# A change to a kernel

A Trainium2 kernel in raw Bass. Each change is traced through the code before it is run; then its result is given, and at the end why.

## The inputs

From the reference program:

~~~python
D_MODEL = 1024
BATCH = 1
SEQ = 256
DEPTH = 2
RET_WIDTH = D_MODEL // 2
RET_HEAD_DIM = 64
RET_HEADS = RET_WIDTH // RET_HEAD_DIM
DIFF_WIDTH = D_MODEL - RET_WIDTH
DIFF_HEAD_DIM = 64
DIFF_V_DIM = 2 * DIFF_HEAD_DIM
DIFF_HEADS = DIFF_WIDTH // DIFF_V_DIM
MIX_WIDTH = RET_WIDTH + DIFF_WIDTH
D_IN_PROJ = 4 * RET_WIDTH + 3 * DIFF_WIDTH
D_FF = -(-8 * D_MODEL // (3 * 256)) * 256
CHUNK = 128
Q_BLOCK = 128
EPS = 1e-6
CHUNK_2 = 64
HEAD_DIM = 64
NORM_EPS = 1e-6
A_HEADS = 4
A_W = A_HEADS * HEAD_DIM
A_LEFT_CHUNKS = 8
A_MAX_REL = 128
B_HEADS = 4
B_Q_LORA = 256
B_KV_LORA = 128
B_NOPE = 64
B_ROPE = 32
B_V = 64
ROPE_THETA = 10000.0
C_HEADS = 4
C_W = C_HEADS * HEAD_DIM
FORGET_BIAS_MEAN = 3.0
CONV_CH = 256
CONV_K = 31
N_BRANCH = 4
BRANCH_W = 256
D_FF_2 = 4 * D_MODEL
IN_SPLITS = (A_W, A_W, A_W,
             B_Q_LORA, B_KV_LORA, B_ROPE,
             C_W, C_W, C_W, C_HEADS,
             CONV_CH, CONV_CH)
IN_COLS = sum(IN_SPLITS)
_drawn_inputs = setup_inputs
def setup_inputs(seed=0):
    out = dict(first_inputs(seed))
    for name, value in second_inputs(seed + 1).items():
        if name != "x":
            out[name + "_2"] = value
    return out
def setup_inputs(seed=0):
    import zlib
    import numpy as np
    out = dict(_drawn_inputs(seed))
    spreads = {}
    factors = {'ret_norm_g': 4.038,
     'dq_norm_g': 3.789,
     'dk_norm_g': 3.652,
     'diff_norm_g': 3.439,
     'b_gate_2': 8.0,
     'rel_bias_2': 4.692,
     'g_q_lat_2': 8.0,
     'g_kv_lat_2': 7.835,
     'b_dw_2': 4.753,
     'g_conv_ln_2': 3.383,
     'b_conv_ln_2': 8.0}
    for name, (base, spread) in spreads.items():
        noise = np.random.default_rng([zlib.crc32(name.encode()), seed]).standard_normal(out[name].shape)
        drawn = base * np.exp(spread * noise) if base else spread * noise
        out[name] = __import__('jax').numpy.asarray(drawn.astype(out[name].dtype))
    for name, factor in factors.items():
        out[name] = (out[name] * factor).astype(out[name].dtype)
    return out
~~~

## The kernel

This version passes the check below. Parts that the changes do not touch are left out, as marked.

~~~python
from contextlib import ExitStack
import numpy as np
import concourse.bass as bass
from concourse import mybir
F32 = mybir.dt.float32
F32R = mybir.dt.float32r
I32 = mybir.dt.int32
ALU = mybir.AluOpType
ACT = mybir.ActivationFunctionType
AX = mybir.AxisListType
P = 128
SEQ = 256
R = SEQ // P
D = 1024
KT = D // P
DEPTH = 2
EPS = 1e-6
NB = 512
RING = 4
AHEAD = 3
FILLS = (4, 2, 2)
LINE = 512
RETW, HD = 512, 64
RH = RETW // HD
DH, DVD = 4, 128
# ... lines 26 to 31 stand in the diff
    0, 256, 512, 768, 1024, 1152, 1184, 1440, 1696, 1952, 1956, 2212)
NBR, BW = 4, 256
FF2 = 4096
TAPS = 31
BQD = 96
CAD = 66
MASKED = -1e30
KTS1 = [4] * 14 + [4] * 4 + [4] * 22 + [4, 4, 4, 4, 4, 2] * 2
# ... lines 40 to 46 stand in the diff
OUT_OF = (0, 0, 1, 0)
PRODUCTS = ("G0", "U0", "U1", "G1", "B0", "G2", "B1", "G3", "B2", "G4", "B3", "G5", "B4", "G6", "B5", "B6", "G7", "B7")
KTS2 = [4] * 2 * len(COLS2)
for name in PRODUCTS:
    KTS2 += {"G": [4, 4], "B": [2]}.get(name[0], [1 if name == "U1" else 2])
KTS2 += [4] * (4 + 16 + 16)
assert len(KTS2) % RING == 0
# ... lines 54 to 58 left out
C_ID, C_INV, C_NEG, C_LI, C_OML, C_POS, C_VEC, C_ROWS, C_HEAD = 0, 128, 144, 176, 178, 180, 182, 222, 350
C_TRI, C_DF, C_DB, C_DA, C_MCH, C_MCA, C_ONE = 384, 512, 1024, 1536, 2048, 2432, 2816
C_W = 2816 + 128
C_UP, C_LOW = C_DF, C_DF + SEQ
G_Q, G_K, G_D, G_R, G_LQ, G_LK, G_W = 72, 74, 76, 78, 80, 84, 88
# ... lines 64 to 76 left out
    for at, unit in ((C_MCH, 64), (C_MCA, 1)):
# ... lines 78 to 89 left out
S_X, S_XM, S_XR = 0, 4, 6
S_Q, S_QR = 8, 40
S_NM, S_RS, S_RC = 72, 80, 88
# ... lines 93 to 100 left out
B_DF, B_DB, B_FB = 0, 16, 32
B_W = 40
class Place:
    def __init__(self, e):
        self.e, self.base, self.k = e, {}, {}
    def now(self, name):
        return self.base.get(name, 0) + self.k.get(name, 0)
    def next(self, name, n=1):
        self.k[name] = self.k.get(name, 0) + n
        return self.now(name)
# ... lines 111 to 122 left out
    def layers(self, per, short=()):
        for l in range(DEPTH):
            k = dict(self.k)
            yield l
            grown = {x: self.k[x] - k.get(x, 0) for x in self.k if self.k[x] != k.get(x, 0)}
            left_out = dict(short) if l == DEPTH - 1 else {}
            due = {x: y - left_out.get(x, 0) for x, y in per.items() if y != left_out.get(x, 0)}
            assert grown == due, (self.e, grown, due)
def bcast(row, at, n):
    return bass.AP(row.tensor, at, [[0, P], [1, n]])
def build(nc, t, out):
    with ExitStack() as ctx:
        def sb(name, shape, dt=F32):
            return ctx.enter_context(nc.sbuf_tensor(name, shape, dt))
        def sem(name):
            return ctx.enter_context(nc.semaphore(name))
# ... lines 139 to 148 left out
        hT_hi, hT_lo = hT[:, 0], hT[:, 1]
        cst = sb("cst", [P, C_W])
        small = cst[:, C_VEC:C_VEC + B_W]
        gcols = sb("gcols", [P, G_W])
        ccols = sb("ccols", [P, DEPTH * 65])
# ... lines 154 to 162 left out
        def over(name, shape, kb, dt=F32):
            n = 4
            for s in shape[1:]:
                n *= s
# ... lines 167 to 172 stand in the diff
        decay01 = over("decay01", [P, 2, 2 * SEQ], 36)
        ret_p = over("ret_p", [P, 2, R * SEQ], 40)
        soft1 = over("soft1", [P, 2, 2, R * SEQ], 44)
# ... lines 176 to 228 left out
        acc, turn, score = [bank[0:2], bank[2:4]], bank[4:6], bank[6:8]
# ... lines 230 to 247 left out
        acc_free = sem("acc_free")
        turned = sem("turned")
        turn_hi = sem("turn_hi")
        turn_free = sem("turn_free")
        scores = sem("scores")
# ... lines 253 to 255 left out
        scaled = sem("scaled")
# ... lines 257 to 260 left out
        squares = sem("squares")
# ... lines 262 to 264 left out
        act_done = sem("act_done")
# ... lines 266 to 271 left out
        act_job = sem("act_job")
# ... lines 273 to 275 left out
        pool_step = sem("pool_step")
        held = sem("held")
        layer_in = sem("layer_in")
# ... lines 279 to 284 stand in the diff
        row_added = sem("row_added")
        row_squares = sem("row_squares")
        gfin_in = sem("gfin_in")
# ... lines 288 to 292 left out
        def hold(e):
            e.sem_inc(held, 1)
        def rows_of(r):
            return slice(r * P, (r + 1) * P)
# ... lines 297 to 299 left out
        def _(sp):
# ... lines 301 to 389 left out
            sp.wait_ge(acc_free, 2 + DEPTH * BLOCKS1 + DEPTH * BLOCKS2 - 1)
# ... lines 391 to 398 left out
        def _(pe):
            q = Place(pe)
            pe.sem_inc(slab_used, RING)
            def open_block():
                pe.wait_ge(acc_free, q.next("blk"))
                return acc[(q.index("blk") - 1) % 2]
            def read_out(blk):
                pe.wait_ge(acc_free, blk + 2)
            def slab_product(a, hi, lo, kts, cols, first, last, between=None):
                pe.wait_ge(lo_ready, q.next("slab") + RING)
                s = (q.index("slab") - 1) % RING
                for j, kt in enumerate(kts):
                    for r in range(R):
                        begin, end = first and j == 0, last and j == len(kts) - 1
# ... lines 413 to 432 left out
            def half_product(a, s, js, kts, first=False, last=False):
                for j, kt in zip(js, kts):
                    for r in range(R):
                        begin, end = first and j == js[0], last and j == js[1]
# ... lines 437 to 444 left out
            def turn_group(pieces, skip=0):
# ... lines 446 to 450 left out
                tr.then_inc(turned, 1 + skip)
# ... lines 452 to 455 left out
            def turn_model(src, groups, skip=0):
                for g in groups:
                    turn_group([(src[:, r, kt * P:(kt + 1) * P], (kt % 2) * SEQ + r * P)
                                for kt in (2 * g, 2 * g + 1) for r in range(R)], skip if g == groups[-1] else 0)
            def turn_x(b, skip=0):
                turn_model(x, (2 * b, 2 * b + 1), skip)
            def turn_added(skip=0):
                read_out(q.now("blk") - 1)
                turn_x(0, skip)
            def at_half(work):
                return lambda j: work() if j == 1 else None
            def first_block(product, cols=NB):
# ... lines 468 to 471 left out
                    turn_x(1)
                product(a, hT_hi, hT_lo, range(0, 4), cols, True, False, at_half(turn_rest))
# ... lines 474 to 488 stand in the diff
                turn_rest()
                a.append(open_block())
                product(a[1], hT_hi, hT_lo, range(0, 4), NB, True, False)
                all_turned()
                for b in range(2):
                    product(a[b], hT_hi, hT_lo, range(4, 8), NB, False, True)
            def turn_pair(qsrc, ksrc):
                return turn_group([(qsrc(0), 0), (qsrc(1), P), (ksrc(0), 2 * P), (ksrc(1), 3 * P)])
            def score_bank():
                pe.wait_ge(scores_out, q.next("scores"))
                return score[(q.index("scores") - 1) % 2]
# ... lines 500 to 509 left out
            pe.wait_ge(lam_terms, 1)
            pe.matmul(score[0][:, 0:2 * DEPTH], ones[0:HD, :], lprod[0:HD, :], start=True, stop=True).then_inc(lam_sums, 1)
# ... lines 512 to 518 stand in the diff
                    for m in range(2):
                        b = score_bank()
                        pe.wait_ge(turn_free, group["diff", h] + 2)
# ... lines 522 to 524 left out
                        mm.then_inc(scores, 1)
# ... lines 526 to 541 left out
                def ret_scores(h):
# ... lines 543 to 548 left out
                    mm.then_inc(scores, 1)
# ... lines 550 to 656 left out
                for _i in q.rounds(5, dict(slab=4, blk=2, turn=2)):
# ... lines 658 to 661 left out
                for b in range(2):
                    a = open_block()
                    for n in range(6):
                        kts = range(4 * n, min(4 * n + 4, FF1 // P))
                        if (b, n) == (0, 4):
                            pe.wait_ge(turn_free, earlier + 2)
                        if (b, n) == (0, 5):
                            all_turned()
# ... lines 670 to 681 stand in the diff
                    if g < 2:
                        group[g] = turn_pair(lambda r: p_a[:, r, g * P:(g + 1) * P],
                                             lambda r: p_a[:, r, AK + g * P:AK + (g + 1) * P])
# ... lines 685 to 690 left out
                def pair_scores(h):
                    pe.wait_ge(scores_out, q.now("scores") + 2)
                    pe.wait_ge(out_free, q.now("out") + 1)
                    pe.wait_ge(turn_free, group[h // 2] + 2)
                    q.next("scores", 2)
                    for at, n, cols in ((0, 0, P), (P, 2 * P, 2 * P)):
                        at_q = slice(0, P) if n == 0 else slice(P, 2 * P)
                        for e in range(2):
# ... lines 699 to 701 left out
                            if n:
                                mm.then_inc(scores, 1)
                def head_scores(h):
                    g = h - 2
                    pe.wait_ge(scores_out, q.next("scores") + 1)
# ... lines 707 to 709 left out
                    pe.matmul(b[:, P:3 * P], s[:, P:2 * P], s[:, 2 * P:4 * P], start=True, stop=True).then_inc(scores, 1)
                def turn_probs(h):
                    pe.wait_ge(scaled, q.next("scaled"))
                    s = soft2[:, h % 2, :]
                    group["probs", h] = turn_group([(s[:, k * P:(k + 1) * P], k * P) for k in range(3)])
                def pair_values(h):
                    pe.wait_ge(turn_free, group["probs", h] + 2)
                    if h == 1:
                        pe.wait_ge(scores_out, q.now("scores") + 2)
# ... lines 719 to 760 left out
                def heads(first, end):
# ... lines 762 to 771 left out
                def side():
# ... lines 773 to 801 left out
                    pe.wait_ge(conv_out, q.next("conv"))
# ... lines 803 to 820 left out
                for name in PRODUCTS:
# ... lines 822 to 827 left out
                    else:
                        if n < 6:
                            pe.wait_ge(out_free, group["branch", n // 2] + 1)
                        else:
                            pe.wait_ge(turn_free, group["conv"] + 2)
# ... lines 833 to 863 left out
                first = [(open_block(), up_slab())]
# ... lines 865 to 869 left out
                for g in range(2):
                    pe.wait_ge(turn_free, q.now("turn") + 1 + g)
                    for opened in first:
# ... lines 873 to 875 left out
                for _i in q.rounds(UPS // 4 - 1, dict(slab=4, blk=4)):
                    for _ in range(4):
                        hidden_block()
                for b in range(2):
                    a = open_block()
                    for n in range(8):
                        if b == 0:
                            pe.wait_ge(hid_lo, q.next("hid", 2))
                        if (b, n) == (1, 7):
# ... lines 885 to 892 stand in the diff
            act.dma_start(cst[:, 0:C_HEAD], t["consts"][:, 0:C_HEAD]).then_inc(ident_in, 16)
            for kt, landed in ((0, tile_in[0]), (2, tile_in[1]), (3, slab_rest_in[0])):
                act.dma_start(w_raw[:, 0, kt, :], t["w_in"][0, kt * P:(kt + 1) * P, COLS1[0]:COLS1[0] + NB]).then_inc(landed, 16)
            act.wait_ge(ident_in, 16)
            act.activation(small[:, B_DF:B_DF + 32], small[:, B_DF:B_DF + 32], ACT.Exp).then_inc(act_done, 1)
# ... lines 898 to 908 left out
            def used(n):
                act.wait_ge(slab_used, q.next("used", n) + RING)
# ... lines 911 to 913 left out
            def read_out(blk):
                act.wait_ge(acc_free, blk + 2)
            def next_turn(skip=0):
                act.wait_ge(turned, q.next("turn") + skip)
                b = turn[(q.index("turn") - 1) % 2]
                q.next("turn", skip)
                return b
            def take_hi(dst):
                b = next_turn()
                n = dst.shape[1] * dst.shape[2]
                act.copy(dst, b[:, 0:n].rearrange("p (c n) -> p c n", n=SEQ)).then_inc(turn_hi, 1)
            def take_model(src_tiles, gain=None, skip=0):
                b = next_turn(skip)
                for j, kt in enumerate(src_tiles):
# ... lines 928 to 933 stand in the diff
                for r in range(R):
                    ins = act.activation(junk[:, :], x[:, r, b * NB:(b + 1) * NB], ACT.Square,
                                         accum_out=stat[:, S_X + 2 * b + r:S_X + 2 * b + r + 1])
                    step(ins) if r == 0 else ins.then_inc(squares, 1)
                act.wait_ge(squares, q.next("squares"))
            def take_x1(gain):
                take_model((4, 5), gain)
                take_model((6, 7), gain)
                read_out(q.now("blk"))
                square_x(1)
            def added(b, gain, n=2):
                if b == 1:
                    take_model((0, 1), gain)
                    take_model((2, 3), gain)
                used(n)
# ... lines 949 to 952 left out
            rstd = [stat[:, S_XR + r:S_XR + r + 1] for r in range(R)]
# ... lines 954 to 968 left out
            act.activation(lam[:, 0:4], score[0][:, 0:4], ACT.Exp).then_inc(act_done, 1)
# ... lines 970 to 976 left out
            for _ in range(AHEAD - 2):
                split_hi()
# ... lines 979 to 985 stand in the diff
            for l in q.layers(per1):
                ahead = iter(KTS1[AHEAD:] + KTS1[:AHEAD])
                def splits(n):
                    for _ in range(n):
                        split_hi(next(ahead))
                projection = [q.now("blk") + n for n in range(len(COLS1) + 1)]
                def take_proj(at, n, function=ACT.Copy):
                    used(n)
                    a = block_of()
                    act.wait_ge(acc_free, q.now("blk") + 1)
                    for r in range(R):
                        ins = act.activation(proj1[:, r, at:at + NB], a[r][:, :], function, scale=rstd[r])
                    ins.then_inc(acc_free, 1)
# ... lines 999 to 1004 left out
                def take_pair(j, gain=None):
# ... lines 1006 to 1009 left out
                    else:
                        hold(act)
                        act.activation(qkT1[:, j, 0:SEQ], b[:, 0:SEQ], ACT.Copy,
                                       scale=gcols[:, bass.ds(l + gain, 1)])
# ... lines 1014 to 1016 left out
                def mixed_hi(kt, gain):
                    b = next_turn()
                    hold(act)
                    act.activation(hT_hi[:, kt:kt + 2, :], b[:, :].rearrange("p (c n) -> p c n", n=SEQ), ACT.Copy,
                                   scale=gcols[:, bass.ds(l + gain, 1)]).then_inc(turn_hi, 1)
                def decays(heads):
                    for h in heads:
                        act.activation(decay[h][:, 0:SEQ], cst[:, C_LOW:C_LOW + SEQ], ACT.Exp,
                                       scale=small[:, bass.ds(l * 8 + B_DB + h, 1)])
                        act.activation(decay[h][:, SEQ:2 * SEQ], cst[:, C_UP:C_UP + SEQ], ACT.Exp,
                                       scale=small[:, bass.ds(l * 8 + B_DF + h, 1)]).then_inc(decay_arg, 1)
                def exponentials(h):
                    act.wait_ge(soft_ready, q.next("soft"))
                    for m in range(2):
                        for r in range(R):
                            n = 4 * (h % 2) + 2 * m + r
                            ins = act.activation(soft1[:, h % 2, m, r * SEQ:(r + 1) * SEQ],
                                                 soft1[:, h % 2, m, r * SEQ:(r + 1) * SEQ], ACT.Exp,
                                                 scale=HD ** -0.5, bias=stat[:, S_NM + n:S_NM + n + 1],
                                                 accum_out=stat[:, S_RS + n:S_RS + n + 1])
                    ins.then_inc(probs, 1)
                def square_outputs(at, cols):
                    act.wait_ge(turn_free, q.now("turn") + 2)
                    if at < NB:
                        act.sem_inc(outputs_in, 1)
                    act.activation(sqo[:, :, at % NB:at % NB + cols], mixed1[:, :, at:at + cols],
                                   ACT.Square).then_inc(squares, 1)
                    q.next("squares")
                def square_heads(n):
                    read_out(q.now("blk"))
                    act.activation(sq1[:, :, n * 512:(n + 1) * 512], proj1[:, :, (DQ, DK)[n]:(DQ, DK)[n] + 512],
                                   ACT.Square).then_inc(squares, 1)
                    q.next("squares")
                take_x1(l * 16)
                act.wait_ge(rstd_ready, q.next("rstd"))
# ... lines 1052 to 1096 left out
                act.wait_ge(scores_out, q.next("scores", 2 * DH + 2) + 2)
# ... lines 1098 to 1119 left out
                def gate(first=False):
# ... lines 1121 to 1124 left out
                    ins.then_inc(act_done, 1)
                splits(2)
                act.wait_ge(rstd_ready, q.next("rstd", 6))
                for i in q.rounds(5, dict(loop4, turn=2)):
                    for j in range(2):
# ... lines 1130 to 1132 left out
                        take_hi(hid1T_hi[:, bass.ds(i * 4 + 2 * j, 2), :])
# ... lines 1134 to 1139 left out
                act.activation(rope[:, :, :, :], angles[:, :, :, :], ACT.Sin)
                splits(2)
                used(6)
# ... lines 1143 to 1157 stand in the diff
                        split_hi(next(ahead))
                projection = [q.now("blk") + n for n in range(len(COLS2) + 3)]
                def ordered():
                    act.wait_ge(turn_free, q.now("turn") + 1)
                def take_block(dst, cols, scales, n):
                    used(n)
                    a = block_of()
                    act.wait_ge(acc_free, q.now("blk") + 1)
                    for r in range(R):
                        ins = act.activation(dst(r), a[r][:, 0:cols], ACT.Copy, scale=scales[r])
                    ins.then_inc(acc_free, 1)
# ... lines 1169 to 1180 left out
                def take_branch(dst):
                    act.wait_ge(heads_out, q.next("heads"))
                    act.copy(dst[:, :, :], score[1][:, :].rearrange("p (c n) -> p c n", n=SEQ)).then_inc(branch_hi, 1)
                def exponentials(h):
                    act.wait_ge(soft_ready, q.next("soft"))
# ... lines 1186 to 1191 left out
                def latents():
                    read_out(projection[4])
                    n = 0
                    for src in (p_b[:, :, QL - AV:QL - AV + 256], p_c[:, :, 0:P]):
                        for r in range(R):
# ... lines 1197 to 1199 left out
                            step(ins) if n < 4 else ins.then_inc(squares, 1)
                    q.next("squares")
                    b = next_turn()
                    for c in range(2):
                        ins = act.activation(lat_hi[:, c, :], b[:, c * SEQ:(c + 1) * SEQ], ACT.Copy,
                                             scale=ccols[:, bass.ds(l * 65 + 62 + c, 1)])
                    ins.then_inc(turn_hi, 1)
                    b = next_turn()
                    act.activation(lat_hi[:, 2, :], b[:, 0:SEQ], ACT.Copy,
                                   scale=ccols[:, bass.ds(l * 65 + 64, 1)]).then_inc(turn_hi, 1)
                def heads(first, end):
                    for h in range(first, end + 2):
# ... lines 1212 to 1225 left out
                        if h == end + 1 == 5:
                            act.wait_ge(act_job, q.next("act_job"))
                            step(act.activation(stat[:, S_A:S_A + 8], stat[:, S_A:S_A + 8], ACT.Exp))
                            act.activation(stat[:, S_A:S_A + 8], stat[:, S_A:S_A + 8], ACT.Ln,
                                           bias=1.0).then_inc(act_done, 1)
                            table_of(ACT.Tanh)
                        yield
                def side():
                    table_of(ACT.Exp)
                    read_out(projection[1])
                    act.activation(p_conv[:, :, 256:512], p_conv[:, :, 256:512], ACT.Tanh, scale=0.5).then_inc(act_done, 1)
# ... lines 1237 to 1257 left out
                    act.wait_ge(conv_in, q.next("conv"))
# ... lines 1259 to 1262 left out
                    for half in range(2):
                        for g in (2 * half, 2 * half + 1):
                            b = next_turn()
                            act.activation(hT_hi[:, 2 * g:2 * g + 2, :], b[:, :].rearrange("p (c n) -> p c n", n=SEQ),
                                           ACT.Copy, scale=0.5).then_inc(turn_hi, 1)
# ... lines 1268 to 1274 left out
                def latent_product(n):
                    if n == 0:
                        act.wait_ge(rstd_ready, q.next("rstd"))
                    dst = (lambda r: qB[:, r].rearrange("p h d -> p (h d)"), lambda r: kvB[:, r, :])[n]
                    take_block(dst, (384, 512)[n], lat[n], 1)
                def gate(u):
# ... lines 1281 to 1283 left out
                    act.activation(gate2[:, u % 2], term2[:, :, :], ACT.Tanh, scale=0.5).then_inc(act_done, 1)
# ... lines 1285 to 1297 left out
                act.wait_ge(rstd_ready, q.next("rstd"))
# ... lines 1299 to 1317 left out
                def hidden_hi(at, j):
                    act.wait_ge(hid_ready, q.next("hid"))
                    act.copy(hid2T_hi[:, bass.ds(at, 2), :], sum2[j % 2][:, :, :]).then_inc(hid_hi, 1)
                q.next("rstd", 2)
                splits(1)
                for i in q.rounds(UPS // 4, dict(loop4, blk=4, hid=4)):
# ... lines 1324 to 1327 left out
                for _ in range(UPS):
                    next(ahead)
                splits(9)
                used(8)
                block_of()
# ... lines 1333 to 1341 stand in the diff
            def square_row(r):
                act.activation(junk[:, :], x[:, r, NB:D], ACT.Square,
                               accum_out=stat[:, S_X + 2 + r:S_X + 3 + r]).then_inc(row_squares, 1)
            act.wait_ge(row_added, DEPTH)
# ... lines 1346 to 1350 left out
            act.wait_ge(rstd_ready, q.next("rstd"))
            act.activation(outrow[:, 0, :], outrow[:, 0, :], ACT.Copy, scale=rstd[0]).then_inc(out_ready, 1)
            act.wait_ge(rstd_ready, q.next("rstd"))
            act.activation(outrow[:, 1, 0:NB], outrow[:, 1, 0:NB], ACT.Copy, scale=rstd[1]).then_inc(out_ready, 1)
# ... lines 1355 to 1358 left out
        def _(dve):
            q = Place(dve)
# ... lines 1361 to 1366 stand in the diff
                ins.then_inc(dve_step, 1)
                dve.wait_ge(dve_step, q.next("step"))
# ... lines 1369 to 1373 left out
            def used(n):
                dve.wait_ge(slab_used, q.next("used", n) + RING)
# ... lines 1376 to 1378 left out
            def next_turn(skip=0):
                dve.wait_ge(turned, q.next("turn") + skip)
# ... lines 1381 to 1383 left out
            def next_hi():
                q.next("turn")
                dve.wait_ge(turn_hi, q.next("turn_hi"))
# ... lines 1387 to 1392 left out
            def lo_with_gain(lo, hi, src, gain):
                return dve.scalar_tensor_tensor(lo, src, gain, hi.bitcast(F32), ALU.mult, ALU.subtract)
            def take_model(tiles, gain, skip=0):
                b = next_hi()
                for j, kt in enumerate(tiles):
                    ins = lo_with_gain(hT_lo[:, kt, :], hT_hi[:, kt, :], b[:, j * SEQ:(j + 1) * SEQ],
# ... lines 1399 to 1404 stand in the diff
                    ins = dve.tensor_tensor(x[:, r, b * NB:(b + 1) * NB], x[:, r, b * NB:(b + 1) * NB],
                                            a[r][:, :], ALU.add)
                ins.then_inc(acc_free, 1)
            def mean(dst, src, n):
                dve.tensor_scalar(dst, src, 1.0 / n, EPS, ALU.mult, ALU.add).then_inc(mean_ready, 1)
            def mean_x():
                dve.wait_ge(squares, q.next("squares", 2))
                step(dve.tensor_tensor(stat[:, S_XM:S_XM + 2], stat[:, S_X:S_X + 2], stat[:, S_X + 2:S_X + 4], ALU.add))
                mean(stat[:, S_XM:S_XM + 2], stat[:, S_XM:S_XM + 2], D)
            def take_x1(gain):
                take_model((4, 5), gain)
                take_model((6, 7), gain)
                mean_x()
            def added(b, gain, n=2):
# ... lines 1419 to 1423 left out
            def root():
                dve.wait_ge(rstd_ready, q.next("rstd"))
            def per_head(at, r, heads, width):
                return stat[:, at + r * heads:at + (r + 1) * heads].unsqueeze(2).to_broadcast([P, heads, width])
            rstd = [stat[:, S_XR + r:S_XR + r + 1] for r in range(R)]
# ... lines 1429 to 1440 left out
            dve.tensor_copy(gcols[:, :], b[:, 0:G_W]).then_inc(turn_free, 1)
# ... lines 1442 to 1448 left out
            slab_lo(0, slice(0, 1)).then_inc(lo_ready, 1)
            take_model((0, 1), 0)
            dve.wait_ge(first_hi, 2)
            slab_lo(0, slice(1, 2)).then_inc(first_lo, 1)
            take_model((2, 3), 0)
            dve.wait_ge(first_hi, 3)
            slab_lo(0, slice(2, 3)).then_inc(first_lo, 1)
            dve.wait_ge(hi_ready, q.next("slab"))
            slab_lo(0, slice(3, 4)).then_inc(first_lo, 1)
            b = next_turn()
            dve.tensor_copy(ccols[:, :], b[:, 0:DEPTH * 65]).then_inc(turn_free, 1)
# ... lines 1460 to 1464 left out
            slab_lo(1, slice(2, 4)).then_inc(lo_ready, 1)
# ... lines 1466 to 1471 left out
            for _ in range(AHEAD - 2):
                split_lo()
            dve.wait_ge(act_done, q.next("act_done", 2))
            dve.tensor_scalar(small[:, B_DF:B_DF + 32], small[:, B_DF:B_DF + 32], -1.0, None,
                              ALU.mult).then_inc(decays_in, 1)
            step(dve.tensor_tensor(lam[:, 0:DEPTH], lam[:, 0:DEPTH], lam[:, DEPTH:2 * DEPTH], ALU.subtract))
            step(dve.tensor_tensor(lam[:, 0:DEPTH], lam[:, 0:DEPTH], cst[:, C_LI:C_LI + DEPTH], ALU.add))
# ... lines 1479 to 1485 stand in the diff
                    for _ in range(n):
                        split_lo(next(ahead))
                def soften(h):
                    for m in range(2):
                        dve.wait_ge(scores, q.next("scores"))
                        slope = 2.0 ** (-8.0 * (h + 1) / DH)
                        dve.scalar_tensor_tensor(soft1[:, h % 2, m, :], cst[:, C_DA:C_DA + R * SEQ],
                                                 -slope * HD ** 0.5, score[m][:, :], ALU.mult, ALU.add
                                                 ).then_inc(scores_out, 1)
                    dve.wait_ge(scores_out, q.now("scores") + 2)
# ... lines 1496 to 1500 left out
                def combine(h):
# ... lines 1502 to 1513 left out
                    dve.sem_inc(dve_ready, 1)
                def retain(heads):
                    for h in heads:
                        dve.wait_ge(scores, q.next("scores"))
# ... lines 1518 to 1523 left out
                def means(at, src, heads, d):
                    dve.wait_ge(squares, q.next("squares"))
# ... lines 1526 to 1540 left out
                def mixed_lo(kt, gain):
                    dve.wait_ge(turn_free, q.now("turn") + 2)
                    b = next_hi()
                    lo_with_gain(hT_lo[:, kt:kt + 2, :], hT_hi[:, kt:kt + 2, :], b[:, :].rearrange("p (c n) -> p c n", n=SEQ),
                                 gcols[:, bass.ds(l + gain, 1)]).then_inc(turn_free, 1)
# ... lines 1546 to 1586 left out
                over_rms(v, v, S_PR, DH, DVD).then_inc(dve_ready, 1)
# ... lines 1588 to 1609 left out
                def up():
                    used(2)
                    a = block_of()
                    dve.wait_ge(act_done, q.next("act_done"))
# ... lines 1614 to 1616 left out
                    ins.then_inc(acc_free, 1)
# ... lines 1618 to 1620 left out
                for i in q.rounds(5, dict(loop4, turn=2, turn_hi=2, act_done=2)):
                    for j in range(2):
# ... lines 1623 to 1625 left out
                        take_lo(hid1T_lo[:, bass.ds(i * 4 + 2 * j, 2), :], hid1T_hi[:, bass.ds(i * 4 + 2 * j, 2), :])
                for _ in range(20):
                    next(ahead)
                up()
                take_lo(hid1T_lo[:, 20:22, :], hid1T_hi[:, 20:22, :])
# ... lines 1631 to 1646 stand in the diff
                        split_lo(next(ahead))
                projection = [q.now("blk") + n for n in range(len(COLS2) + 3)]
                done = q.now("act_done")
                q.next("act_done", 2 + 2 * NBR)
# ... lines 1651 to 1653 left out
                def soften(h):
                    dve.wait_ge(scores, q.next("scores"))
                    bias = abias[:, h, :] if h < 4 else cst[:, C_MCA:C_MCA + 384] if h < 8 else cst[:, C_MCH:C_MCH + 384]
# ... lines 1657 to 1659 left out
                    dve.wait_ge(scores_out, q.now("scores") + 2)
# ... lines 1661 to 1664 left out
                def scale_probs(h):
# ... lines 1666 to 1670 left out
                    ins.then_inc(scaled, 1)
# ... lines 1672 to 1675 left out
                def latents():
                    dve.wait_ge(squares, q.next("squares"))
# ... lines 1678 to 1686 left out
                    lo_with_gain(lat_lo[:, 2, :], lat_hi[:, 2, :], b[:, 0:SEQ],
                                 ccols[:, bass.ds(l * 65 + 64, 1)]).then_inc(turn_free, 1)
                def heads(first, end):
                    for h in range(first, end + 2):
# ... lines 1691 to 1701 left out
                        if h == end + 1 == 5:
                            dve.wait_ge(acc_free, projection[5] + 2)
# ... lines 1704 to 1707 left out
                            dve.tensor_tensor(a8, m, z, ALU.min).then_inc(act_job, 1)
                            step(dve.tensor_scalar(z, z, 0.0, None, ALU.min))
                        yield
                def side():
                    dve.wait_ge(act_done, done + 1)
# ... lines 1713 to 1719 left out
                    dve.sem_inc(turn_free, 1)
# ... lines 1721 to 1796 left out
                def gate(u):
# ... lines 1798 to 1804 left out
                    ins.then_inc(acc_free, 1)
                def branch_product(u, gates):
                    used(1)
                    a = block_of()
                    dve.wait_ge(act_done, done + 2 + gates)
# ... lines 1810 to 1813 left out
                    ins.then_inc(acc_free, 1)
                    if u >= 2:
                        dve.wait_ge(acc_free, q.now("blk") + 2)
                        step(dve.tensor_tensor(mix2[:, :, cols], mix2[:, :, cols], term2[:, :, :], ALU.add))
                        if u >= 6:
                            dve.sem_inc(dve_ready, 1)
# ... lines 1820 to 1831 left out
                for s in range(40):
# ... lines 1833 to 1847 left out
                    if s == 10:
                        dve.wait_ge(act_done, done + 2)
# ... lines 1850 to 1852 left out
                def hidden_sum(j):
                    used(1)
                    a = block_of()
                    dve.wait_ge(cross_ready, q.next("hid"))
                    for n in range(2):
                        ins = dve.tensor_tensor(sum2[j % 2][:, n, :], a[n][:, 0:SEQ], cross2[:, n, :], ALU.add)
                    ins.then_inc(acc_free, 1)
                    dve.wait_ge(acc_free, q.now("blk") + 2)
                    dve.scalar_tensor_tensor(sum2[j % 2][:, :, :], sum2[j % 2][:, :, :], 0.0, sum2[j % 2][:, :, :],
                                             ALU.max, ALU.mult).then_inc(hid_ready, 1)
                def hidden_lo(at, j):
                    dve.wait_ge(hid_hi, q.now("hid"))
                    dve.tensor_tensor(hid2T_lo[:, bass.ds(at, 2), :], sum2[j % 2][:, :, :],
                                      hid2T_hi[:, bass.ds(at, 2), :].bitcast(F32), ALU.subtract).then_inc(hid_lo, 1)
# ... lines 1867 to 1872 left out
                for i in q.rounds(UPS // 4, dict(loop4, blk=4, hid=4)):
# ... lines 1874 to 1877 left out
                for _ in range(UPS):
# ... lines 1879 to 1881 left out
                splits(8)
                used(8)
# ... lines 1884 to 1894 stand in the diff
                used(8)
                add_row(a, 1, 1).then_inc(acc_free, 1)
            dve.wait_ge(squares, q.next("squares"))
# ... lines 1898 to 1906 left out
            dve.wait_ge(rstd_ready, q.next("rstd", 2))
            dve.tensor_scalar(outrow[:, 1, NB:D], outrow[:, 1, NB:D], rstd[1], None, ALU.mult).then_inc(out_rest_ready, 1)
        @block.gpsimd
        def _(pool):
# ... lines 1911 to 1914 left out
            half = cst[:, C_NEG:C_NEG + 32]
            def root(dst, src, n):
                pool.wait_ge(mean_ready, q.next("mean"))
                pool.tensor_tensor(dst, src, half[:, 0:n], ALU.pow).then_inc(rstd_ready, 1)
# ... lines 1919 to 1924 left out
            for l in q.layers(dict(mean=7, outputs=2, decay=RH, blk=BLOCKS1, step=STEPS_POOL1)):
# ... lines 1926 to 1945 left out
                pool.wait_ge(acc_free, q.now("blk") + 7 + 2)
# ... lines 1947 to 1951 left out
            for l in q.layers(dict(mean=4, blk=BLOCKS2, step=STEPS_POOL2)):
                root_x()
                pool.wait_ge(acc_free, q.next("blk", 5) + 2)
# ... lines 1955 to 1972 left out
                pool.wait_ge(acc_free, q.next("blk", 3) + 2)
# ... lines 1974 to 1995 left out
def kernel(**inputs):
# ... lines 1997 to 2002 left out
    heads = [inputs[name][l] for name in ("dq_norm_g", "dk_norm_g", "diff_norm_g", "ret_norm_g",
# ... lines 2004 to 2021 left out
~~~

## The check

Each version is built for the chip and then run in the instruction-level simulator with its race detector on. The run must end, and the outputs must be finite and agree with the reference within bounds. A version can fail by a data race, a semaphore race, a deadlock, NaN or inf, wrong values, a read of memory that it has not written, or a refusal by the build. The simulator fills memory that was never written with NaN and refuses most reads of bytes that still belong to an earlier tile.

## Change 1, to the kernel above

~~~diff
--- before.py
+++ after.py
@@ -26,6 +26,7 @@
 PROJ1 = 4 * RETW + 3 * 512
 RQ, RK, RV, RG, DQ, DK, DV = (i * 512 for i in range(7))
 FF1 = 2816
+QUADS, QUAD = 4, 32
 HALF = NB // 2
 PROJ2 = 2468
 AQ, AK, AV, QL, KL, KR, CQ, CK, CV, CF, DVAL, DGATE = (
@@ -40,7 +41,7 @@
 assert len(KTS1) % RING == 0
 UPS = FF2 // HALF
 BLOCKS1, BLOCKS2 = 7 + 2 + 11 + 2, 5 + 2 + 16 + 2 + UPS + 2
-TURNS1, TURNS2 = 4 + 4 + 4 + 4 + 4 + 4 + 4 + 11 + 4 + 1, 2 + 1 + 1 + 10 + 12 + 1 + 1 + 4 + 4 + 4
+TURNS1, TURNS2 = 2 + 4 + 4 + 4 + 4 + 4 + 4 + 11 + 4 + 1, 2 + 1 + 1 + 10 + 12 + 1 + 1 + 4 + 4 + 2
 assert not (BLOCKS1 % 2 or TURNS1 % 2 or TURNS2 % 2)
 COLS2 = ((DVAL, 512), (AQ, 512), (AV, 512), (KL, 512), (KL + 512, DVAL - KL - 512))
 ORDER = (0, 2, 1, 3)
@@ -167,6 +168,8 @@
             at = int(kb * 1024)
             assert at + n <= arena_bytes, (name, at + n)
             return nc.alloc_sbuf_tensor_at(name, shape, dt, offset=base_at + at)
+        xT1 = over("xT1", [P, KT // 2, SEQ], 56)
+        xT2 = cst[:, C_DF:C_DF + 1024].rearrange("p (k n) -> p k n", n=SEQ)
         proj1 = over("proj1", [P, R, PROJ1], 0)
         sq1 = proj1[:, :, RV:RV + D]
         qkT1 = over("qkT1", [P, 4, 512], 28)
@@ -279,6 +282,9 @@
         bgate_in = [sem(f"bgate_in{i}") for i in range(2)]
         cross_ready = sem("cross_ready")
         hid_ready = sem("hid_ready")
+        half_turned = sem("half_turned")
+        half_hi = sem("half_hi")
+        half_lo = sem("half_lo")
         hid_hi = sem("hid_hi")
         hid_lo = sem("hid_lo")
         row_out = sem("row_out")
@@ -474,15 +480,21 @@
                 all_turned()
                 product(a, hT_hi, hT_lo, range(4, 8), cols, False, True)
             def first_pair(product, by_tiles=False):
-                pe.wait_ge(turn_free, q.now("turn"))
+                if by_tiles:
+                    pe.wait_ge(turn_free, q.now("turn"))
+                    q.next("half", 2)
+                else:
+                    pe.wait_ge(half_lo, q.next("half"))
                 last, turned_to, a = q.now("blk"), q.now("turn"), [open_block()]
                 def turn_rest():
                     read_out(last)
                     pe.wait_ge(x_rest_in, 16)
                     turn_x(1)
                 def next_of_first(j):
-                    if j == 1:
+                    if j == 1 and by_tiles:
                         pe.wait_ge(turn_free, turned_to + 1)
+                    if j == 1 and not by_tiles:
+                        pe.wait_ge(half_lo, q.next("half"))
                     if by_tiles and j < 3:
                         pe.wait_ge(first_lo, j + 1)
                 product(a[0], hT_hi, hT_lo, range(0, 4), NB, True, False, next_of_first)
@@ -512,7 +524,7 @@
             fill(FILLS[2])
             pe.wait_ge(rows_in, 16)
             turn_group([(crows[0:65, l, :], l * 65) for l in range(DEPTH)])
-            for l in q.layers(dict(slab=len(KTS1), blk=BLOCKS1, turn=TURNS1, scores=16, dve=9)):
+            for l in q.layers(dict(slab=len(KTS1), blk=BLOCKS1, turn=TURNS1, scores=16, dve=9, half=2)):
                 projection = [q.now("blk") + n for n in range(len(COLS1) + 1)]
                 group, item = {}, {}
                 def diff_scores(h):
@@ -670,12 +682,11 @@
                         slab_product(a, hid1T_hi, hid1T_lo, kts, NB, n == 0, n == 5)
                         if (b, n) == (0, 0):
                             turn_hid1(last)
-                        if b == 1 and n == 1:
-                            turn_added(skip=1)
+                        if (b, n) == (1, 1):
+                            q.next("turn")
             pe.wait_ge(consts_in, 16)
             for l in q.layers(dict(slab=len(KTS2), blk=BLOCKS2, turn=TURNS2, scores=12, pool=2, dve=6, hid=UPS,
-                                          scaled=12, conv=1, out=3),
-                              dict(turn=2)):
+                                          scaled=12, conv=1, out=3, half=2)):
                 projection = [q.now("blk") + n for n in range(len(COLS2) + 3)]
                 group = {}
                 def turn_head(g):
@@ -885,8 +896,6 @@
                             rows_in_turn(a, hid2T_hi, hid2T_lo, range(28, 32))
                         else:
                             slab_product(a, hid2T_hi, hid2T_lo, range(4 * n, 4 * n + 4), NB, n == 0, n == 7)
-                        if b == 1 and n == 1 and l < DEPTH - 1:
-                            turn_added()
         @block.scalar
         def _(act):
             q = Place(act)
@@ -928,6 +937,13 @@
                     g = gcols[:, bass.ds(gain + kt, 1)]
                     ins = act.activation(hT_hi[:, kt, :], b[:, j * SEQ:(j + 1) * SEQ], ACT.Copy, scale=g)
                 ins.then_inc(turn_hi, 1)
+            def take_half(xT, gain):
+                act.wait_ge(half_turned, q.next("half"))
+                for tiles in ((0, 1), (2, 3)):
+                    for kt in tiles:
+                        ins = act.activation(hT_hi[:, kt, :], xT[:, kt, :], ACT.Copy,
+                                             scale=gcols[:, bass.ds(gain + kt, 1)])
+                    ins.then_inc(half_hi, 1)
             def table_of(function):
                 act.activation(spare[:, :], cst[:, C_ID:C_ID + 1], function)
             def square_x(b):
@@ -979,7 +995,7 @@
             act.dma_start(cst[:, C_TRI:C_W], t["consts"][:, C_TRI:C_W]).then_inc(consts_in, 16)
             act.wait_ge(x_rest_in, 16)
             per = dict(slab=len(KTS1), used=len(KTS1), blk=BLOCKS1, turn=TURNS1,
-                       soft=DH, rstd=7, squares=9, scores=16,
+                       half=1, soft=DH, rstd=7, squares=9, scores=16,
                        **{f"in{s}": 16 * len(KTS1) // RING for s in range(RING)})
             per1 = dict(per, step=STEPS_ACT1)
             loop4 = dict(slab=4, used=4, blk=2, **{f"in{s}": 16 for s in range(RING)})
@@ -1143,15 +1159,16 @@
                 block_of()
                 read_out(q.now("blk"))
                 square_x(0)
-                take_model((0, 1), l * 16 + 16)
-                take_model((2, 3), l * 16 + 16, skip=1)
-                splits(4)
+                q.next("turn")
+                splits(1)
+                take_half(xT1, l * 16 + 16)
+                splits(3)
                 used(6)
                 block_of()
-            per2 = dict(heads=3, slab=len(KTS2), used=len(KTS2), blk=BLOCKS2, turn=TURNS2, soft=12, act_job=1,
+            per2 = dict(half=1, heads=3, slab=len(KTS2), used=len(KTS2), blk=BLOCKS2, turn=TURNS2, soft=12, act_job=1,
                         rstd=4, squares=5, conv=1, hid=UPS, step=STEPS_ACT2,
                         **{f"in{s}": 16 * len(KTS2) // RING for s in range(RING)})
-            for l in q.layers(per2, dict(used=8, slab=AHEAD, turn=2, **{f"in{s}": 16 for s in range(AHEAD)})):
+            for l in q.layers(per2, dict(half=1, used=8, slab=AHEAD, **{f"in{s}": 16 for s in range(AHEAD)})):
                 ahead = iter(KTS2[AHEAD:] + KTS2[:AHEAD])
                 def splits(n):
                     for _ in range(n):
@@ -1333,9 +1350,9 @@
                 read_out(q.now("blk"))
                 square_x(0)
                 if l < DEPTH - 1:
-                    take_model((0, 1), l * 16 + 48)
-                    take_model((2, 3), l * 16 + 48)
-                splits(6 if l < DEPTH - 1 else 6 - AHEAD)
+                    splits(1)
+                    take_half(xT2, l * 16 + 48)
+                splits(5 if l < DEPTH - 1 else 6 - AHEAD)
                 if l < DEPTH - 1:
                     used(8)
                 block_of()
@@ -1361,6 +1378,7 @@
             dve.sem_inc(lo_ready, RING)
             dve.sem_inc(acc_free, 2)
             dve.sem_inc(turn_free, 2)
+            dve.sem_inc(half_lo, 2)
             dve.sem_inc(scores_out, 2)
             dve.sem_inc(out_free, 1)
             def step(ins):
@@ -1399,6 +1417,21 @@
                                        gcols[:, bass.ds(gain + kt, 1)])
                 ins.then_inc(turn_free, 1 + skip)
                 q.next("turn", skip)
+            def turn_half(xT, first, end):
+                if first == 0:
+                    dve.wait_ge(acc_free, q.now("blk") + 2)
+                for at in range(first, end):
+                    here, there = (slice(k * QUAD, (k + 1) * QUAD) for k in divmod(at, QUADS))
+                    ins = dve.transpose(xT[there, :, :].rearrange("p k (r t) -> p r k t", r=R)[:, :, :, here],
+                                        x[here, :, 0:NB].rearrange("p r (k t) -> p r k t", t=P)[:, :, :, there])
+                if end == QUADS * QUADS:
+                    ins.then_inc(half_turned, 1)
+            def take_half(xT, gain):
+                for tiles in ((0, 1), (2, 3)):
+                    dve.wait_ge(half_hi, q.next("half"))
+                    for kt in tiles:
+                        ins = lo_with_gain(hT_lo[:, kt, :], hT_hi[:, kt, :], xT[:, kt, :], gcols[:, bass.ds(gain + kt, 1)])
+                    ins.then_inc(half_lo, 1)
             def add_x(b):
                 a = block_of()
                 for r in range(R):
@@ -1479,7 +1512,7 @@
             step(dve.tensor_scalar(lam[:, 0:DEPTH], lam[:, 0:DEPTH], -1.0, None, ALU.mult))
             loop4 = dict(slab=4, used=4, blk=2)
             for l in q.layers(dict(slab=len(KTS1), used=len(KTS1), blk=BLOCKS1, turn=TURNS1,
-                                          turn_hi=4 + 4 + 11 + 4, squares=9, rstd=7, act_done=11, scores=16,
+                                          half=2, turn_hi=2 + 4 + 11 + 4, squares=9, rstd=7, act_done=11, scores=16,
                                           decay=RH, probs=DH, gated=2, step=STEPS_DVE1)):
                 ahead = iter(KTS1[AHEAD:] + KTS1[:AHEAD])
                 def splits(n):
@@ -1631,16 +1664,19 @@
                 splits(7)
                 used(6)
                 add_x(0)
-                splits(1)
-                take_model((0, 1), l * 16 + 16)
-                take_model((2, 3), l * 16 + 16, skip=1)
-                splits(4)
+                turn_half(xT1, 0, 8)
+                splits(1)
+                turn_half(xT1, 8, 16)
+                splits(1)
+                take_half(xT1, l * 16 + 16)
+                splits(3)
                 used(6)
                 add_x(1)
+                q.next("turn")
             for l in q.layers(dict(slab=len(KTS2), used=len(KTS2), row=1, blk=BLOCKS2, turn=TURNS2,
-                                          turn_hi=2 + 1 + 4 + 4 + 4, squares=5, rstd=4, act_done=10, hid=UPS, scores=12,
+                                          half=2, turn_hi=2 + 1 + 4 + 4 + 2, squares=5, rstd=4, act_done=10, hid=UPS, scores=12,
                                           probs=12, branch_hi=3, layer_in=64, bgate0=64, bgate1=64, step=STEPS_DVE2),
-                              dict(slab=AHEAD, turn=2, turn_hi=2)):
+                              dict(half=2, slab=AHEAD)):
                 ahead = iter(KTS2[AHEAD:] + KTS2[:AHEAD])
                 def splits(n):
                     for _ in range(n):
@@ -1884,11 +1920,15 @@
                 a = block_of()
                 add_row(a, 0, 0)
                 add_row(a, 0, 1).then_inc(acc_free, 1)
-                splits(1)
                 if l < DEPTH - 1:
-                    take_model((0, 1), l * 16 + 48)
-                    take_model((2, 3), l * 16 + 48)
-                splits(6 if l < DEPTH - 1 else 6 - AHEAD)
+                    turn_half(xT2, 0, 8)
+                    splits(1)
+                    turn_half(xT2, 8, 16)
+                    splits(1)
+                    take_half(xT2, l * 16 + 48)
+                    splits(5)
+                else:
+                    splits(7 - AHEAD)
                 a = block_of()
                 dve.wait_ge(row_out, q.next("row"))
                 add_row(a, 1, 0).then_inc(row_added, 1)
~~~

### Trace

1. Hunks in order.
 - Constants: `QUADS, QUAD = 4, 32`. `TURNS1` first term 4→2, so 44→42; `TURNS2` last term 4→2, so 40→38.
 - New buffers: `xT1` in the arena at 56 KiB, 4 KiB per partition; `xT2`, a view of `cst[:, 512:1536]`.
 - Semaphores `half_turned`, `half_hi`, `half_lo`.
 - PE `first_pair`: waits on `half_lo` unless `by_tiles`. Layer dict gains `half=2`.
 - PE end of phase 1: `turn_added(skip=1)` becomes `q.next("turn")`. End of phase 2: `turn_added()` removed, and the short dict with it.
 - ACT: new `take_half`; ends of both phases use it; phase 1 also does `q.next("turn")`. Dicts changed.
 - DVE: `half_lo` starts at 2; new `turn_half`, `take_half`; both layer ends use them; phase 1 ends with `q.next("turn")`; `turn_hi` totals drop by 2.

2. Transpose addressing. For `at=0`, `here`=0:32 and `there`=0:32. For `at=7`, divmod(7,4)=(1,3): `here`=32:64, `there`=96:128. For `at=15` both are 96:128. Source is x[token here, r, k, column there], shape [32,2,4,32]; destination is xT[there, r, k, here], the same shape. Each innermost 32 x 32 block moves x[t, r, k*128+d] to xT[d, k, r*128+t], the layout that `take_half` reads. All 16 quadrant pairs are covered by the calls 0..8 and 8..16. The Trainium skill gives the VectorE transpose as 32x32 blocks, SBUF to SBUF, which fits. There is one tensor input, so the hang rule about two SBUF inputs in different quadrants does not apply.

3. Is x complete before `turn_half` reads it? `add_x(0)` ends in `ins.then_inc(acc_free, 1)`, and `turn_half` at `first == 0` does `dve.wait_ge(acc_free, q.now("blk") + 2)`. With 2 starting credits that is every block including this one. In phase 2 `add_row(a, 0, 1).then_inc(acc_free, 1)` plays the same part. Closed.

4. Does `xT2` destroy constants still needed? It covers columns 512..1535, that is `C_DF`, `C_UP`, `C_LOW` and the `C_DB` area. The printed readers, `decays`, are in the phase 1 layer loop. `xT2` is written only in phase 2 at `l < DEPTH - 1`, after both phase 1 layers. Printed phase 2 `soften` reads `C_MCA` (2432) and `C_MCH` (2048). No conflict in printed lines. The arena neighbours of `xT1` at 56..60 KiB are left out; nothing is concluded there.

5. `half_*` counts. DVE raises `half_turned` once at the end of phase 1 layers 0 and 1, and once in phase 2 layer 0: 3 in all. ACT waits 1, 2, 3. ACT gives 2 `half_hi` each time; DVE waits 1..6. `half_lo` is 2+6=8. PE takes numbers 1,2 by `q.next("half", 2)` in the `by_tiles` case, then waits 3,4, then 5,6, then 7,8. With one `first_pair` per layer, as `half=2` asserts, all are met. The wait at `j == 1` takes the second number, before tiles 2 and 3. These counts close.

6. May ACT write `hT_hi` tiles 0..3 while PE still reads the old ones? The wait on `half_turned` follows `add_x(0)`, which needs block b=0 of the down product, issued by PE after every product that reads `hT`; the Trainium skill has matmuls start and complete in program order. DVE's writes of `hT_lo` follow `half_hi`. Closed.

7. The turn counters in phase 1. Before: two x groups at the layer end, the last with skip=1. The printed `tr.then_inc(turned, 1 + skip)` raised the semaphore by 3 for 3 counts; DVE `ins.then_inc(turn_free, 1 + skip)` and `q.next("turn", skip)` likewise raised `turn_free` by 3. Semaphore and count agreed.
 After: PE does `if (b, n) == (1, 1): q.next("turn")`, ACT does `q.next("turn")`, DVE does `q.next("turn")`. Is any of these an instruction? `Place.next` is `self.k[name] = self.k.get(name, 0) + n` and a return of `now`: Python bookkeeping only. No increment of `turned` or `turn_free` goes with it.
 The layer asserts still hold: PE 44 - 3 + 1 = 42, ACT the same, DVE the same. So the build's count check is silent.

8. Can another line make up the missing increment? The diff adds none: the new `then_inc` targets are `half_turned`, `half_hi`, `half_lo`, and the only new `sem_inc` is `dve.sem_inc(half_lo, 2)`. `dve.sem_inc(turn_free, 1)` in phase 2 `side()` is unchanged and far later. A spare increment of `turned` in the passing code would have let ACT read a turn bank before its transpose landed, so there is no surplus to draw on. Hence from the end of phase 1 layer 0, `turned` and `turn_free` are each one behind the counts.

9. Follow phase 1 layer 1. Let T be the count after layer 0, skip included; `turned` reaches T-1 and `turn_free` reaches 2+(T-1)=T+1. PE opens `first_pair`: `half_lo` 3 and 4 arrive, the product of tiles 0..3 runs, then `turn_rest()` calls `turn_x(1)`, two groups counted T+1 and T+2.
 The wait inside `turn_group` is left out. With two banks and two credits it would be `turn_free >= T+1` for the first, which is met. Its transpose raises `turned` to T.
 ACT in `take_x1` calls `next_turn`: `act.wait_ge(turned, q.next("turn") + skip)` wants T+1. It must await the second group's increment.
 DVE's `take_model((4, 5))` calls `next_hi`, waiting on `turn_hi` from ACT, so `turn_free` stays T+1. The second group would want T+2 and PE stops. PE waits for DVE, DVE for ACT, ACT for PE.

10. Check without the unseen wait. Suppose the second group did issue: `turned` is T+1, and ACT takes the first group. For the second, ACT wants T+2, which only a third group can give. PE next calls `all_turned()`, before the products of tiles 4..7. Its body is unseen, but those products need `hT` tiles 6 and 7, which ACT cannot produce without that increment; a wait for them cannot be met. Also the printed `pe.wait_ge(turn_free, q.now("turn") + 2)` form used elsewhere could never be reached with one increment short. The halt holds either way.

11. Phase 2's removal: two groups and two counts go on all three engines with no bare count left, so that part is balanced. The `square_x` and `splits` totals in phase 1 (DVE 1+4 before, 1+1+3 now; ACT 4 before, 1+3 now) and phase 2 (DVE 7 both, ACT 6 both) agree.

12. Weighing: the transposes, the `half_*` handshake and the printed uses of `cst` stand. The bare `q.next("turn")` on three engines leaves `turned` and `turn_free` short after the first phase 1 layer, on every schedule, and the first turn of layer 1 then stalls ACT, DVE and PE in a ring. The unseen arena overlap at 56 KiB is only a possible earlier fault. The forecast is a hang.

Verdict before the run: it deadlocks (chance of passing: 5 in 100).

### Result

The version deadlocked.

~~~text
DeadlockException: Deadlock detected!
simulate(): machine quiescent with 39 timeline(s) still parked — deadlock:
  core 0 I-11593: parked on SemWait { wait: SyncWait { sync_type: semaphore, id: 139, ant_name: Some("mean_ready"), wait_mode: sem_ge_imm, wait_value: Some(8), wait_reg: None }, receive_overhead_ns: 35 }
  core 0 I-2332: parked on SemWait { wait: SyncWait { sync_type: semaphore, id: 128, ant_name: Some("turn_free"), wait_mode: sem_ge_imm, wait_value: Some(48), wait_reg: None }, receive_overhead_ns: 29 }
[cut]
~~~

## Trying a fix

Step 9 found it. With 4 counts before the layers and 42 in one, T is 46: `turn_free` 48 is PE's T+2, and `mean_ready` 8 the first mean after layer 0's seven. The printed message is cut. The bare count needs real increments of `turned` and `turn_free`.

~~~diff
--- before.py
+++ after.py
@@ -684,4 +684,6 @@
                             turn_hid1(last)
                         if (b, n) == (1, 1):
+                            pe.wait_ge(turn_free, q.now("turn") + 2)
+                            pe.sem_inc(turned, 1)
                             q.next("turn")
             pe.wait_ge(consts_in, 16)
@@ -1673,4 +1675,5 @@
                 used(6)
                 add_x(1)
+                dve.sem_inc(turn_free, 1)
                 q.next("turn")
             for l in q.layers(dict(slab=len(KTS2), used=len(KTS2), row=1, blk=BLOCKS2, turn=TURNS2,
~~~

Both semaphores again match their counts, and the even `TURNS1` stays. PE first waits until every earlier bank is released, so its `turned` increment follows the waits that did not count it. DVE's increment follows block b=1, hence that PE wait. No total or space changes. The remaining risk is a fault that the deadlock hid, chiefly an overlap of `xT1` at 56 KiB with left-out arena tenants. Chance of passing: 81 in 100.

The patched version passed the check.

The run confirms that the added increments end the deadlock and that `xT1` raises no fault; the patched version was not run on a chip. The patch cures the fault and gives up no part of the change. PE's added wait was not tested alone, and the products of b=0 already need the last hidden tiles. Taking the eighth mean as layer 1's first, and 4 as the turn counts before the layers, assumes that the left-out lines there hold no others. The printed message names no engine; that the `turn_free` wait is PE's is read from its value.

## Why change 1 failed

The code sets the rule: a count that engines wait on needs a real increment for each step, and `Place.next` only advances a Python number, which is all that the `layers` assertion sees. Before the change, `skip=1` supplied the extra increment on the last group's transpose and on its release. A chip would hang too, since the Trainium skill lists unsatisfiable semaphore waits among the causes of hangs.

The trace in hindsight. Step 7 decided it, and step 9 followed it to the right wait. One step contains a false quotation. Step 10 speaks of "the printed `pe.wait_ge(turn_free, q.now("turn") + 2)` form"; that form is printed for `act` and `dve`, while PE's printed count-based waits use `q.now("turn")`, `+ 1 + g`, or a saved count plus 1 or 2. Its first argument, that ACT would need a third group, holds without it. Step 9 assumed the unseen wait in `turn_group`, which the reported value supports; step 10 leaned on the unseen body of `all_turned`, and it passes over the `open_block()` and the product of tiles 0..3 that PE reaches before that call. The possible overlap at 56 KiB left open in steps 4 and 12 caused no failure: the patched version keeps `xT1` there.

To carry over. When a change removes or moves work whose instructions increment a semaphore, check that the real increments left still make up every bookkeeping step that a later wait relies on, because a per-layer assertion on counts cannot see the semaphore.
